# A change to a kernel

A Trainium2 kernel in raw Bass. Each change is traced through the code before it is run; then its result is given, and at the end why.

## The inputs

From the reference program:

~~~python
D_MODEL = 1024
BATCH = 1
SEQ = 256
DEPTH = 2
DEC_BATCH = 8
DEC_SEQ = 4
PAST_LEN = 2048
PAGE_SIZE = 128
MIX_WIDTH = D_MODEL
CONV_WIDTH = MIX_WIDTH // 2
CONV_K = 3
DN_HEADS = 4
DN_HEAD_DIM = (MIX_WIDTH - CONV_WIDTH) // DN_HEADS
DN_WIDTH = DN_HEADS * DN_HEAD_DIM
DN_CONV_K = 4
DN_CHUNK = 64
D_FF = 2816
N_EXPERTS = 8
TOP_K = 2
D_EXPERT = D_FF // 2
N_DENSE = (DEPTH + 1) // 2
N_MOE = DEPTH // 2
DEEPNORM_ALPHA = (2.0 * DEPTH) ** 0.25
DEEPNORM_BETA = (8.0 * DEPTH) ** -0.25
LN_EPS = 1e-5
RMS_EPS = 1e-6
OFF_CB = 0
OFF_CC = OFF_CB + CONV_WIDTH
OFF_CH = OFF_CC + CONV_WIDTH
OFF_QKV = OFF_CH + CONV_WIDTH
OFF_Z = OFF_QKV + 3 * DN_WIDTH
OFF_BETA = OFF_Z + DN_WIDTH
OFF_A = OFF_BETA + DN_HEADS
P_TOTAL = OFF_A + DN_HEADS
kernel_name = 'hymba_conv_gdn_deepnorm_adaln_step'
F32 = jnp.float32
_drawn_inputs = setup_inputs
def setup_inputs(seed: int = 0) -> dict:
    key = jax.random.key(seed)
    ks = jax.random.split(key, 32)
    nrm = jax.random.normal
    d = D_MODEL
    dt = jnp.exp(jax.random.uniform(ks[10], (DEPTH, DN_HEADS), F32, np.log(1e-3), np.log(1e-1)))
    return {
        'x_prompt': nrm(ks[0], (BATCH, SEQ, d), F32),
        'x_sample': nrm(ks[1], (DEC_BATCH, DEC_SEQ, d), F32),
        'state_conv': nrm(ks[2], (DEPTH, DEC_BATCH, CONV_K - 1, CONV_WIDTH), F32),
        'state_dn_conv': nrm(ks[3], (DEPTH, DEC_BATCH, DN_CONV_K - 1, 3 * DN_WIDTH), F32),
        'state_dn': 0.1 * nrm(ks[4], (DEPTH, DEC_BATCH, DN_HEADS, DN_HEAD_DIM, DN_HEAD_DIM), F32),
        'c_prompt': nrm(ks[5], (BATCH, d), F32),
        'c_sample': nrm(ks[6], (DEC_BATCH, d), F32),
        'w_in': nrm(ks[7], (DEPTH, d, P_TOTAL), F32) * d ** -0.5,
        'conv_w': nrm(ks[8], (DEPTH, CONV_K, CONV_WIDTH), F32) * CONV_K ** -0.5,
        'dn_conv_w': nrm(ks[9], (DEPTH, DN_CONV_K, 3 * DN_WIDTH), F32) * DN_CONV_K ** -0.5,
        'a_log': jnp.log(jax.random.uniform(ks[11], (DEPTH, DN_HEADS), F32, 1.0, 16.0)),
        'dt_bias': dt + jnp.log(-jnp.expm1(-dt)),
        'dn_norm_w': 1.0 + 0.02 * nrm(ks[12], (DEPTH, DN_HEAD_DIM), F32),
        'w_out': nrm(ks[13], (DEPTH, MIX_WIDTH, d), F32) * MIX_WIDTH ** -0.5 * DEEPNORM_BETA,
        'w_ada': nrm(ks[14], (DEPTH, d, 6 * d), F32) * d ** -0.5 * 0.2,
        'b_ada': 0.02 * nrm(ks[15], (DEPTH, 6 * d), F32),
        'ln_g': 1.0 + 0.02 * nrm(ks[16], (DEPTH, 2, d), F32),
        'ln_b': 0.02 * nrm(ks[17], (DEPTH, 2, d), F32),
        'w_ff_gate': nrm(ks[18], (N_DENSE, d, D_FF), F32) * d ** -0.5,
        'w_ff_up': nrm(ks[19], (N_DENSE, d, D_FF), F32) * d ** -0.5,
        'w_ff_down': nrm(ks[20], (N_DENSE, D_FF, d), F32) * D_FF ** -0.5 * DEEPNORM_BETA,
        'w_router': nrm(ks[21], (N_MOE, d, N_EXPERTS), F32) * d ** -0.5,
        'b_router': 0.01 * nrm(ks[22], (N_MOE, N_EXPERTS), F32),
        'w_exp_gate': nrm(ks[23], (N_MOE, N_EXPERTS, d, D_EXPERT), F32) * d ** -0.5,
        'w_exp_up': nrm(ks[24], (N_MOE, N_EXPERTS, d, D_EXPERT), F32) * d ** -0.5,
        'w_exp_down': nrm(ks[25], (N_MOE, N_EXPERTS, D_EXPERT, d), F32) * D_EXPERT ** -0.5 * DEEPNORM_BETA,
    }
def setup_inputs(seed=0):
    import zlib
    import numpy as np
    out = dict(_drawn_inputs(seed))
    spreads = {}
    factors = {'dn_norm_w': 7.359, 'b_router': 4.078}
    for name, (base, spread) in spreads.items():
        noise = np.random.default_rng([zlib.crc32(name.encode()), seed]).standard_normal(out[name].shape)
        drawn = base * np.exp(spread * noise) if base else spread * noise
        out[name] = jnp.asarray(drawn.astype(out[name].dtype))
    for name, factor in factors.items():
        out[name] = (out[name] * factor).astype(out[name].dtype)
    return out
~~~

## The kernel

This version passes the check below. Parts that the changes do not touch are left out, as marked.

~~~python
from contextlib import ExitStack
import concourse.bass as bass
from concourse import mybir
F32 = mybir.dt.float32
F32R = mybir.dt.float32r
ALU = mybir.AluOpType
ACT = mybir.ActivationFunctionType
AX_X = mybir.AxisListType.X
P = 128
D = 1024
KT = D // P
NP_ = 256
# ... lines 13 to 15 left out
N = NP_ + NS
DEPTH = 2
# ... lines 18 to 29 left out
NE = 8
DX = FF // 2
XT = DX // P
# ... lines 33 to 42 left out
W_IN = [('k', 8), ('k', 9), ('q', 6), ('q', 7), ('v', 10), ('v', 11),
# ... lines 44 to 49 left out
UNIT = 32
MOVING = 2 * N // UNIT - 1
NSLOT = (NE + MOVING) * UNIT
TT = 96
NTT = N // TT
SETS = 7
PER = P // UNIT
# ... lines 57 to 65 left out
ACT_COPIES = list(range(1, 14, 2))
POOL_COPIES = [8, 14]
DVE_COPIES = [j for j in range(MOVING) if j not in ACT_COPIES + POOL_COPIES]
def width(s):
    return WIDTH[XS[s][1]] if XS[s][0] != 'down' else 512
def set_of(j):
    return NE // PER + j // PER
def order(s):
    return [0, 1, 6, 2, 3, 4, 5] if s == NX - 1 else list(range(SETS))
def set_done(s, t):
    return SETS * s + order(s).index(t) + 1
# ... lines 77 to 83 stand in the diff
for _x in range(6):
    AT7[DOWN0 + 3 + _x // 3, 2 * (_x % 3)] = ('rest', _x % 3, _x // 3)
for _h in range(2):
    for _x in range(2):
        AT7[(DOWN0 + 5, DOWN1 + 6)[_h], 2 * _x] = ('gate', _h, _x)
for _c in range(3):
    AT7[DOWN1 + 2 + _c, 0] = ('out', _c)
IN7 = [('iota',)] + [AT7[_at] for _at in sorted(AT7)]
UG_CUT = (0, NSLOT // 2, NSLOT)
NUG = 2 * KT
ROWS = [min(P, N - c * P) for c in range(3)]
# ... lines 95 to 341 left out
        elif s[0] in ('pt', 'wo') and s[3] == 0:
# ... lines 343 to 417 left out
def rep(ap, at, n):
    a = ap.unsqueeze(at)
    shape = list(a.shape)
    shape[at] = n
    return a.broadcast_to(shape)
def program(nc, ins, outs, steps=None):
    steps = STEPS if steps is None else steps
    with ExitStack() as ctx:
# ... lines 426 to 428 left out
        def S(name):
            if name not in sems:
                sems[name] = ctx.enter_context(nc.semaphore(name))
            return sems[name]
        bank = [ctx.enter_context(nc.psum_tensor(f"bank{i}", [P, 512], F32)) for i in range(8)]
        full = [S(f"bank_full{i}") for i in range(8)]
        read = [S(f"bank_read{i}") for i in range(8)]
# ... lines 436 to 450 left out
        ident = sb("ident", [P, P])
        ones = sb("ones", [P, P])
        tri = sb("tri", [P, P])
# ... lines 454 to 476 left out
        base = nc.sbuf_base
        base = (base + 63) // 64 * 64
# ... lines 479 to 547 left out
        X = nc.alloc_sbuf_tensor_at("X", [P, NU, P], F32, offset=hi_at)
# ... lines 549 to 578 left out
        def at_m(name, off, shape, dt=F32):
            n = 1
            for x in shape[1:]:
                n *= x
            assert mask_at + 4 * (off + n) <= limit, (name, mask_at + 4 * (off + n) - limit)
            return nc.alloc_sbuf_tensor_at(name, shape, dt, offset=mask_at + 4 * off)
# ... lines 585 to 590 left out
        SGX = nc.alloc_sbuf_tensor_at("SGX", [P, SETS - 1, 512], F32, offset=uh_at)
        SGU = nc.alloc_sbuf_tensor_at("SGU", [P, P], F32, offset=uh_at + 4 * (SETS - 1) * 512)
        ZO = nc.alloc_sbuf_tensor_at("ZO", [P, 3, D], F32, offset=uh_at)
# ... lines 594 to 602 stand in the diff
        YL = at_m("YL", o + SETS * 512, [P, SETS, 512], F32R); o += 2 * SETS * 512
# ... lines 604 to 610 stand in the diff
        GSL = at_m("GSL", o, [P, SETS]); o += 8
# ... lines 612 to 617 stand in the diff
        PR = at_m("PR", o, [TT, NTT, NE]); o += NTT * NE
        EQ = at_m("EQ", o, [TT, NTT, NE]); o += NTT * NE
        SELP = at_m("SELP", o, [TT, 2 * NTT + 1, NE]); o += (2 * NTT + 1) * NE
# ... lines 621 to 626 left out
        G12 = at_m("G12", o, [TT, 2 * NTT]); o += 8
# ... lines 628 to 632 left out
        ENDS = at_m("ENDS", o, [TT, NE]); o += NE
        SHIFT = at_m("SHIFT", o, [TT, NE]); o += NE
        FIRST = at_m("FIRST", o, [TT, NE]); o += NE
# ... lines 636 to 641 stand in the diff
        def weights(s, j):
            if j < NE:
                return XW[:, s % RING, j, 0:width(s)]
# ... lines 645 to 660 left out
        def _(sp):
# ... lines 662 to 674 left out
            def step(s, i, base):
# ... lines 676 to 678 left out
                if k == 'start':
                    for c in range(3):
                        rows = min(P, N - c * P)
                        src = ins['x_prompt'][0, c * P:(c + 1) * P, :] if c < 2 else \
                            ins['x_sample'].rearrange("s t d -> (s t) d")
                        sp.dma_start(XIN[0:rows, c, :], src).then_inc(S("x_loaded"), 16)
# ... lines 685 to 750 left out
                elif k == 'moe':
                    w_of = {'gate': ins['w_exp_gate'], 'up': ins['w_exp_up'], 'down': ins['w_exp_down']}
                    for s_, (kind, c, k_) in enumerate(XS):
                        for half in range(2):
# ... lines 755 to 758 left out
                            else:
                                sp.wait_ge(S("x_set"), SETS * (s_ - RING) + 1 + half)
                                sp.wait_ge(S("act_copied"), len(ACT_COPIES) * (s_ - RING + 1))
                                sp.wait_ge(S("dve_copied"), len(DVE_COPIES) * (s_ - RING + 1))
# ... lines 763 to 766 left out
                        if s_ == RING:
                            sp.dma_start(GLB[:, 0, :], ins['ln_g'][l, 1:2, :].broadcast_to([P, D])).then_inc(S("p_loaded"), 16)
                            sp.dma_start(GLB[:, 1, :], ins['ln_b'][l, 1:2, :].broadcast_to([P, D])).then_inc(S("p_loaded"), 16)
            walk(step)
        @block.gpsimd
        def _(pool):
            count = [0]
            def then(ins_):
                count[0] += 1
                ins_.then_inc(S("pool_step"), 1)
                pool.wait_ge(S("pool_step"), count[0])
# ... lines 778 to 841 left out
            pool.wait_ge(S("o_squared"), DEPTH)
            pool.memset(WR[:, :, :], 0.0).then_inc(S("router_cleared"), 1)
            pool.wait_ge(S("units_known"), 1)
            unit = {j: pool.value_load(XID[0:1, j:j + 1], min_val=0, max_val=NE - 1) for j in POOL_COPIES}
            pool.wait_ge(S("nst_stored"), 64 * DEPTH)
            for s_ in range(NX):
                for j in POOL_COPIES:
# ... lines 849 to 852 left out
                    pool.tensor_copy(weights(s_, NE + j).unsqueeze(1),
                                     XW[:, s_ % RING, bass.ds(unit[j], 1), 0:width(s_)]).then_inc(S("pool_copied"), 1)
        @block.tensor
        def _(pe):
# ... lines 857 to 882 left out
            def spin(b, c, n):
                for _ in range(n):
                    pe.matmul(bank[b][:, c:c + P], ones[:, :], ident[:, :], start=True, stop=True)
# ... lines 886 to 916 left out
            def step(s, i, base):
# ... lines 918 to 920 left out
                if k == 'start':
                    pe.wait_ge(S("ident_made"), 1)
                    pe.wait_ge(S("x_loaded"), 48)
                    for d in range(KT):
                        for c in range(3):
                            rows = min(P, N - c * P)
# ... lines 927 to 929 left out
                elif k == 'params':
# ... lines 931 to 936 left out
                    pe.matmul(bank[1][:, 0:16], ones[0:1, :], ROW[0:1, :], start=True, stop=True).then_inc(full[1], 1)
# ... lines 938 to 1022 left out
                elif k == 'wo':
# ... lines 1024 to 1031 left out
                    elif t == 0:
                        wh = hi[half_of(x)][:, :].rearrange("p (k n) -> p k n", k=KT)
                        wl = lo[half_of(x)][:, :].rearrange("p (k n) -> p k n", k=KT)
                        for ds in [W_LOW[0:6]] + [(d,) for d in W_LOW[6:]]:
                            for y in range(2):
                                if y == 1 and ds[0] == W_LOW[0]:
                                    fill(base, 1)
                                for d in ds:
                                    if y == 0:
                                        pe.wait_ge(S("w_split"), KT * l + W_LOW.index(d) + 1)
# ... lines 1042 to 1059 left out
                elif k == 'gc':
# ... lines 1061 to 1067 left out
                    for b, u0, n_ in ((3, 0, 4), (6, 4, 4), (7, 8, 1)):
                        fill(base, b)
                        pe.matmul(bank[b][:, 0:n_ * P], ones[:, :], GU[:, u0:u0 + n_, :], start=True, stop=True).then_inc(full[b], 1)
# ... lines 1071 to 1208 left out
                elif k == 'c2':
# ... lines 1210 to 1222 left out
                    pe.matmul(bank[3][:, 0:P], WQ[:, 1, :], ident[:, :], start=False, stop=True).then_inc(full[3], 1)
# ... lines 1224 to 1314 left out
                elif k == 'moe':
                    fill(base, 7)
                    pe.matmul(bank[7][0:TT, P:2 * P], ones[:, 0:TT], tri[:, :], start=True, stop=True).then_inc(full[7], 1)
# ... lines 1318 to 1351 left out
                    pe.wait_ge(S("router_dve"), ROUTER_DVE.index("sel_made") + 1)
# ... lines 1353 to 1361 left out
                    turn_u(3)
                    for v in range(NUG):
                        d, c0, c1 = v % KT, UG_CUT[v // KT], UG_CUT[v // KT + 1]
# ... lines 1365 to 1371 stand in the diff
                            pe.wait_ge(S("onehot_made"), 2)
                        if 3 <= v < 6:
                            pe.wait_ge(S("uth_made"), 6 if v > 3 else 4)
# ... lines 1375 to 1384 left out
                    def set_waits(s_, t):
# ... lines 1386 to 1388 left out
                        else:
                            pe.wait_ge(S("act_copied"), copied(ACT_COPIES, s_, t))
                            pe.wait_ge(S("dve_copied"), copied(DVE_COPIES, s_, t))
# ... lines 1392 to 1405 left out
                    def unit_set(s_, t):
# ... lines 1407 to 1409 left out
                        for q in range(PER if t < SETS - 1 else width(s_) // P):
                            if t < SETS - 1:
                                u = PER * t + q
                                to, w_ = bank[t][UNIT * q:UNIT * q + UNIT, 0:width(s_)], weights(s_, u)
                            else:
                                u = PER * t
                                to, w_ = bank[t][UNIT * q:UNIT * q + UNIT, 0:P], weights(s_, u)[:, q * P:q * P + P]
# ... lines 1417 to 1440 stand in the diff
                        n_f = WIDTH[c] // P
                        if t == SETS - 1:
                            n_ = UNIT * n_f
                            return pe.transpose(bank[7][:, 0:n_], SGU[0:n_, :], ident[0:n_, 0:n_])
                        for f in range(n_f):
                            mm = pe.transpose(bank[7][:, f * P:f * P + P], SGX[:, t, f * P:f * P + P], ident[:, :])
# ... lines 1447 to 1451 left out
                    def gate_rows(h, x):
                        for j in range(4):
                            g_ = mod[:, l, 5 * KT + 4 * h + j, :]
# ... lines 1455 to 1466 left out
                    for s_ in range(NX):
                        for t in order(s_):
                            unit_set(s_, t)
# ... lines 1470 to 1479 stand in the diff
                                    mm = turn_x(*of)
                                elif what == 'gate':
                                    mm = gate_rows(*of)
                                else:
                                    mm = out(*of)
                                mm.then_inc(full[7], 1)
                    pe.wait_ge(read[7], base[7] + len(IN7))
# ... lines 1487 to 1494 left out
        def _(act):
# ... lines 1496 to 1523 left out
            def step(s, i, base):
# ... lines 1525 to 1527 left out
                if k == 'start':
                    act.wait_ge(S("c_loaded"), 32)
                    act.activation(CSI[:, :], CIN[:, :], ACT.Silu).then_inc(S("c_silu"), 1)
                    for d in range(1, KT, 2):
                        got(base, d)
                        act.copy(xT[:, d, :], bank[d][:, 0:N]).then_inc(read[d], 1)
# ... lines 1534 to 1537 left out
                elif k == 'ada':
                    if ada_ends(l, s[2]):
# ... lines 1540 to 1542 left out
                        act.copy(adas[:, :], bank[4][:, :]).then_inc(read[4], 1)
                elif k == 'nu':
# ... lines 1545 to 1547 left out
                    if which == 2:
                        act.wait_ge(full[7], base[7] + 1)
                        act.copy(IOTA[:, 0:P], bank[7][0:TT, P:2 * P]).then_inc(read[7], 1)
# ... lines 1551 to 1576 left out
                elif k == 'ba':
                    got(base, 7)
                    act.copy(pb[:, 0:N - NS], bank[7][:, 0:NP_])
                    act.copy(pb[:, NP_:NP_ + P].rearrange("p (h t) -> p h t", h=H), rep(bank[7][:, NP_:N], 1, H)).then_inc(read[7], 1)
# ... lines 1581 to 1626 left out
                elif k == 'pt':
                    t = s[3]
                    b = t
                    if k == 'pt':
                        what, blk_ = W_IN[s[2]]
# ... lines 1632 to 1644 left out
                        elif what == 'c':
                            got(base, b)
                            act.wait_ge(read[t], base[t])
                            act.copy(CTM[:, t, :], bank[b][:, 0:N]).then_inc(read[b], 1)
# ... lines 1649 to 1682 left out
                elif k == 'st_out':
                    q = s[2]
                    got(base, 5)
                    act.copy(NST2[:, :] if q == 2 else NST[:, q * 512:q * 512 + 512], bank[5][0:27, :]).then_inc(read[5], 1)
# ... lines 1687 to 1704 left out
                elif k == 'mt':
                    for q, b in enumerate((2, 3, 6)):
# ... lines 1707 to 1709 left out
                        act.copy(MT[:, us, :], bank[b][:, 0:w_]).then_inc(read[b], 1)
                elif k == 'wt':
# ... lines 1712 to 1715 left out
                    act.copy(WM[:, :, :, 0:NT], bank[3][:, 0:P].rearrange("p (h q t) -> p h q t", h=H, q=NSEQ)).then_inc(read[3], 1)
                elif k == 'c0':
                    got(base, 7)
                    act.copy(OT[:, :, 0:P], bank[7][:, :].rearrange("p (h t) -> p h t", h=H)).then_inc(read[7], 1)
                elif k == 'c2':
                    got(base, 7)
                    act.copy(OT[:, :, P:NP_], bank[7][:, :].rearrange("p (h t) -> p h t", h=H)).then_inc(read[7], 1)
# ... lines 1723 to 1733 left out
                elif k == 'cs_out':
                    got(base, 6)
                    act.copy(NSC[:, :], bank[6][0:18, :]).then_inc(read[6], 1)
# ... lines 1737 to 1793 left out
                elif k == 'moe':
                    act.wait_ge(S("router_pe"), ROUTER_PE.index("logits_made") + 1)
                    act.copy(pb[:, 0:N], bank[6][:, 0:N]).then_inc(S("logits_copied"), 1)
                    def ut_hi(x):
                        act.wait_ge(S("ut_full"), x + 1)
                        v = slice(x // NTT * 512, x // NTT * 512 + 512)
                        act.copy(UTH[:, x % NTT, v], bank[x][0:TT, :]).then_inc(S("uth_made"), 1)
                    for x in range(3):
                        ut_hi(x)
                    act.wait_ge(S("router_dve"), ROUTER_DVE.index("logits_shifted") + 1)
# ... lines 1804 to 1808 left out
                    act.wait_ge(S("nst_stored"), 64 * DEPTH)
                    unit = {}
                    def copy(s_, j):
                        act.copy(weights(s_, NE + j).unsqueeze(1),
                                 XW[:, s_ % RING, bass.ds(unit[j], 1), 0:width(s_)]).then_inc(S("act_copied"), 1)
                    for v in range(0, NUG, 2):
# ... lines 1815 to 1828 stand in the diff
                        kind, c, k_ = XS[s_]
                        w_ = width(s_)
                        for t in order(s_):
                            if k_ == LASTK[kind] and kind == 'gate':
                                act.wait_ge(S("x_set"), set_done(s_, t))
                                dst, src = (SGX[:, t, 0:w_], bank[t][:, 0:w_]) if t < SETS - 1 else \
                                    (SGU[0:w_ // PER, :], bank[t][0:w_ // PER, 0:P])
                                act.activation(dst, src, ACT.Silu).then_inc(S("gate_read"), 1)
# ... lines 1837 to 1842 stand in the diff
                                    act.activation(YH[:, t, :], ZT[:, :], ACT.Copy).then_inc(S("yh_made"), 1)
                            js = [j for j in ACT_COPIES if set_of(j) == t]
                            if js and s_ + 1 < NX:
# ... lines 1846 to 1848 left out
                                for j in js:
                                    copy(s_ + 1, j)
                            if (s_, t) not in AT7:
                                continue
# ... lines 1853 to 1859 stand in the diff
                                n_f = WIDTH[x] // P
                                n_ = P if y < SETS - 1 else UNIT
                                act.copy(HX[:, 4 * x:4 * x + n_f, y * P:y * P + n_],
                                         bank[7][:, 0:n_f * n_].rearrange("p (f w) -> p f w", f=n_f)).then_inc(read[7], 1)
                                act.wait_ge(read[7], base[7] + IN7.index(AT7[s_, t]) + 1)
                                act.nop().then_inc(S("h_turned"), 1)
                            elif what == 'rest':
                                read7(AT7[s_, t])
                                x, h = of
                                act.copy(ZO[0:ROWS[x], x, 512 * h:512 * h + 512], bank[7][0:ROWS[x], :]).then_inc(read[7], 1)
                            elif what == 'gate':
                                read7(AT7[s_, t])
                                n_ = (P, NS)[of[1]]
                                act.copy(GT[0:n_, of[1], :], bank[7][0:n_, :]).then_inc(read[7], 1)
                    exps()
                    for c in range(3):
# ... lines 1876 to 1878 left out
                        act.wait_ge(S("ln_rstd"), 2 * DEPTH - 1 + 2 * c + 1)
# ... lines 1880 to 1888 left out
        def _(dve):
            count = [0]
            count_u = [0]
            def then(ins_):
                count[0] += 1
                ins_.then_inc(S("dve_step"), 1)
                dve.wait_ge(S("dve_step"), count[0])
# ... lines 1896 to 1908 left out
            def centre(q):
                v = xT[:, 2 * q:2 * q + 2, :]
                dve.tensor_tensor(v, v, rep(LNM[:, :], 1, 2), ALU.subtract).then_inc(S("norm_dve"), 1)
            def make_u(U, fac, add, q, wide=True):
# ... lines 1913 to 1915 left out
                dve.tensor_tensor(v, xs, rep(fac[:, d, 1:], 3, NT), ALU.mult).then_inc(S("u_scaled"), 1)
# ... lines 1917 to 1921 left out
                dve.tensor_tensor(v, v, rep(add[:, d, 1:], 3, NT), ALU.add).then_inc(S("u_made"), 1)
# ... lines 1923 to 1933 left out
            def u_low(l, q):
                dve.wait_ge(S("uh_made"), QTR * l + q + 1)
                v = slice(2 * q, 2 * q + 2)
                dve.tensor_tensor(UL[:, v, :], U32[:, v, :], UH[:, v, :].bitcast(F32), ALU.subtract).then_inc(S("u_split"), 1)
            def w_low(l, d, x):
                dve.wait_ge(S("w_hi"), KT * l + W_HI.index(d) + 1)
                dve.tensor_tensor(WIL[:, d, :], x, WIH[:, d, :].bitcast(F32), ALU.subtract).then_inc(S("w_split"), 1)
            def low(n, m, r, b):
# ... lines 1942 to 1944 left out
                dve.tensor_tensor(lo[s_][:, 0:cols], raw[:, (n + b) % RAW, 0:cols],
                                  hi[s_][:, 0:cols].bitcast(F32), ALU.subtract).then_inc(S("lo_made"), 1)
# ... lines 1947 to 1951 left out
            def step(s, i, base):
# ... lines 1953 to 2026 left out
                elif k in ('pt', 'wo'):
# ... lines 2028 to 2045 left out
                    else:
                        what, blk_ = W_IN[s[2]]
# ... lines 2048 to 2151 left out
                elif k == 'ul':
                    dve.wait_ge(S("u_hi_made"), 2 * l + 2)
                    dve.wait_ge(full[1], TILE_FULL[l, 6, 1])
                    for h in range(2):
                        dve.tensor_tensor(UL[:, 4 * h:4 * h + 4, :], UM[:, 4 * h:4 * h + 4, :], UH2[h][:, :, :].bitcast(F32),
                                          ALU.subtract).then_inc(S("u_low_made"), 1)
                elif k == 'ts':
# ... lines 2159 to 2162 left out
                    dve.tensor_tensor(part(lo_x[slot][:, :]), part(raw[:, slot, :]), home[HOMES[j]][:, :, :].bitcast(F32),
                                      ALU.subtract).then_inc(S("tile_split"), 1)
# ... lines 2165 to 2194 left out
                elif k == 'tm':
# ... lines 2196 to 2199 left out
                    dve.tensor_tensor(TTm[:, :, :], rep(ident[:, :], 1, NU), TTm[:, :, :], ALU.subtract).then_inc(S("t_made"), 1)
# ... lines 2201 to 2204 left out
                elif k == 'Y' and s[3] == 'C':
                    got(base, 5)
                    dve.tensor_tensor(TTm[:, DEC, :], TTm[:, DEC, :], bank[5][:, 0:P], ALU.subtract).then_inc(read[5], 1)
                    dve.wait_ge(read[5], base[5] + 1)
                elif k == 'X' and s[2] < 32:
                    for b, v in diagonal(s[3]):
                        got(base, b)
                        dve.tensor_tensor(X[v, 0:DEC, v], bank[b][v, 0:32 * DEC].rearrange("p (u t) -> p u t", u=DEC),
                                          rep(lev[s[2]][v, v], 1, DEC), ALU.mult).then_inc(read[b], 1)
                    for b, _ in diagonal(s[3]):
                        dve.wait_ge(read[b], base[b] + 1)
                elif k == 'Y' and s[2] < 32:
                    for b, v in diagonal(s[3]):
                        got(base, b)
                        both = Tboth[v, :, 0:DEC, v]
                        dve.tensor_tensor(both, both, bank[b][v, :].rearrange("p (x u t) -> p x u t", x=2, u=DEC),
                                          ALU.subtract).then_inc(read[b], 1)
# ... lines 2222 to 2235 left out
                elif k == 'Y':
                    b, bt, us = GRP[s[3]]
                    n_ = len(us)
                    if s[2] >= 32:
                        for to, up, down in corners(s[2]):
# ... lines 2241 to 2247 left out
                            dve.tensor_tensor(v, v, src(up), ALU.subtract).then_inc(read[b], 1)
# ... lines 2249 to 2261 left out
                elif k == 'c1':
# ... lines 2263 to 2266 left out
                    dve.tensor_tensor(V[:, DEC, :], bank[3][:, 0:P], WQ[:, 0, :], ALU.subtract).then_inc(read[3], 1)
# ... lines 2268 to 2307 left out
                elif k == 'lnm':
                    which = 2 * l + s[2]
                    o_ = which * KT
                    g_, b_ = pT[:, 1, o_:o_ + KT], pT[:, 1, 32 + o_:32 + o_ + KT]
# ... lines 2312 to 2322 left out
                    dve.tensor_scalar(LNM[:, :], bank[6][:, 0:N], 1.0 / D, None, ALU.mult).then_inc(S("norm_dve"), 1)
# ... lines 2324 to 2329 left out
                    dve.scalar_tensor_tensor(LNR[:, :], bank[7][:, 0:N], 1.0 / D, MSQ[:, :], ALU.mult,
                                             ALU.subtract).then_inc(S("norm_dve"), 1)
# ... lines 2332 to 2334 left out
                elif k == 'nu':
                    which = 2 * l + s[2]
                    s2 = (which + 1) % 2
                    dve.wait_ge(S("norm_dve"), norm_count(NORM_DVE, which, "centre2"))
# ... lines 2339 to 2347 stand in the diff
                    U_ = UM if s2 == 0 else U32
                    def make(q):
                        dve.wait_ge(S("norm_dve"), norm_count(NORM_DVE, which, f"scale{q}"))
# ... lines 2351 to 2370 left out
                elif k == 'ffn':
                    dve.wait_ge(S("sd_stored"), 16)
                    dve.wait_ge(S("sp_stored"), 16)
                    def finish(r, c):
# ... lines 2375 to 2387 left out
                        dve.tensor_tensor(HL[:, bass.ds(j * 2, 2), :], HF[:, :, :], HH[:, bass.ds(j * 2, 2), :].bitcast(F32),
                                          ALU.subtract).then_inc(S("h_split"), 1)
# ... lines 2390 to 2419 left out
                elif k == 'moe':
# ... lines 2421 to 2430 left out
                    dve.wait_ge(S("router_pe"), ROUTER_PE.index("logits_turned") + 1)
# ... lines 2432 to 2440 left out
                    dve.tensor_tensor(PR[:, :, :], lg, rep(top, 2, NE), ALU.subtract).then_inc(S("router_dve"), 1)
# ... lines 2442 to 2445 left out
                    dve.nop().then_inc(S("router_dve"), 1)
                    def ut_lo(x):
                        dve.wait_ge(S("uth_made"), x + 1)
# ... lines 2449 to 2454 stand in the diff
                    place = bank[6][0:TT, 4 * NE:7 * NE].rearrange("p (c j) -> p c j", c=NTT)
                    then(dve.tensor_tensor(TMP8[:, :, :], rep(bank[6][0:TT, 7 * NE:8 * NE], 2, NE),
                                           rep(IOTA[:, UNIT - 1:NE * UNIT:UNIT], 1, NE), ALU.is_gt))
                    then(dve.tensor_reduce(UNITS[:, :], TMP8[:, :, :], AX_X, ALU.add))
                    then(dve.tensor_tensor(TMP8[:, :, :], rep(UNITS[:, :], 1, NE), BEFORE[:, :, :], ALU.mult))
# ... lines 2460 to 2468 left out
                    def onehot(v):
# ... lines 2470 to 2475 left out
                        op.then_inc(S("onehot_made"), 1)
                    onehot(slice(UG_CUT[0], UG_CUT[1]))
                    ut_lo(1)
                    ut_lo(2)
                    ut_lo(3)
                    ut_lo(4)
# ... lines 2482 to 2487 stand in the diff
                    then(dve.tensor_reduce(XIDF[:, :], TMPX[:, :, :], AX_X, ALU.add))
                    dve.tensor_scalar(XID[:, :], XIDF[:, :], NE - 1.0, None, ALU.min).then_inc(S("units_known"), 1)
                    def gates():
                        dve.wait_ge(S("router_exp"), 1)
                        then(dve.tensor_tensor(PR[:, :, :], PR[:, :, :], SEL[:, :, :], ALU.mult))
                        then(dve.tensor_reduce(top, PR[:, :, :], AX_X, ALU.add))
                        then(dve.reciprocal(top, top))
                        then(dve.tensor_tensor(PR[:, :, :], PR[:, :, :], rep(top, 2, NE), ALU.mult))
# ... lines 2496 to 2507 stand in the diff
                    dve.wait_ge(S("nst_stored"), 64 * DEPTH)
                    x_loaded(dve, 0, 0)
                    x_loaded(dve, 0, 1)
                    for v in range(1, NUG, 2):
# ... lines 2512 to 2521 stand in the diff
                        r_ = ROWS[c]
                        dve.tensor_tensor(ZT[0:r_, :], bank[b][0:r_, :], GT[0:r_, c // 2, :], ALU.mult).then_inc(signal, 1)
                        dve.wait_ge(signal, n_)
                        then(dve.tensor_tensor(ZO[0:r_, c, v], ZT[0:r_, :], ZO[0:r_, c, v], ALU.add))
                        return dve.bn_stats(BS[0:r_, c, h, :], ZO[0:r_, c, v])
                    for s_ in range(NX):
                        kind, c, k_ = XS[s_]
                        w_ = width(s_)
                        for t in order(s_):
# ... lines 2531 to 2536 left out
                            elif k_ == LASTK[kind] and kind == 'down':
                                if t < SETS - 1:
                                    dve.wait_ge(S("yh_made"), SETS * c + order(s_).index(t) + 1)
                                    dve.scalar_tensor_tensor(YL[:, t, :], bank[t][:, :], GSL[:, t:t + 1], YH[:, t, :].bitcast(F32),
                                                             ALU.mult, ALU.subtract).then_inc(S("yl_made"), 1)
                                else:
# ... lines 2543 to 2546 left out
                                    dve.wait_ge(S("yh_made"), SETS * c + order(s_).index(t) + 1)
                                    dve.tensor_tensor(YL[:, t, :], ZT[:, :], YH[:, t, :].bitcast(F32),
                                                      ALU.subtract).then_inc(S("yl_made"), 1)
                            js = [j for j in DVE_COPIES if set_of(j) == t]
                            if js and s_ + 1 < NX:
# ... lines 2552 to 2554 left out
                                for j in js:
                                    copy(s_ + 1, j)
# ... lines 2557 to 2570 stand in the diff
                    def centred(c):
                        rows = ROWS[c]
                        dve.wait_ge(S("y_made"), c + 1)
                        then(dve.scalar_tensor_tensor(ZO[0:rows, c, :], ZO[0:rows, c, :], MV[0:rows, c, 0:1],
                                                      GLB[0:rows, 0, :], ALU.subtract, ALU.mult))
                    def closed(c):
                        rows = ROWS[c]
                        dve.wait_ge(S("ln_rstd"), 2 * DEPTH - 1 + 2 * c + 2)
# ... lines 2579 to 2611 left out
~~~

## The check

Each version is built for the chip and then run in the instruction-level simulator with its race detector on. The run must end, and the outputs must be finite and agree with the reference within bounds. A version can fail by a data race, a semaphore race, a deadlock, NaN or inf, wrong values, a read of memory that it has not written, or a refusal by the build. The simulator fills memory that was never written with NaN and refuses most reads of bytes that still belong to an earlier tile. The race detector takes semaphore waits and drains, with what follows from them, as order. Queue order serves between TensorE's matmuls and transposes, except in the row-tile case below; on another engine it does not order a compute instruction's write after an earlier compute instruction's read, whatever the distance. It also counts as data races, when nothing orders them, two engines on one PSUM bank and 32-partition quadrant, reads included; two matmuls from different row tiles of one tiling mode into one bank and quadrant; and two Pool instructions in which different Q7 cores both read or both write the same 16 partitions, the cores being counted from each operand's start partition. A wait on an engine's compute instruction covers its earlier compute instructions. Most reads of SBUF or PSUM bytes last written under another tensor's name are refused, padding included.

## Change 1, to the kernel above

~~~diff
--- before.py
+++ after.py
@@ -77,7 +77,6 @@
 def copied(js, s, t):
     return len(js) * s + sum(set_of(j) <= t for j in js)
 AT7 = {(2, t): ('mask', t) for t in range(SETS)}
-AT7[3, 0] = ('share',)
 for _c in range(len(WIDTH)):
     for _t, _at in enumerate(((1, 0), (1, 2), (1, 4), (1, 6), (2, 1), (2, 3), (2, 5))):
         AT7[2 * KT * (_c + 1) + _at[0], _at[1]] = ('turn', _c, _t)
@@ -594,9 +593,9 @@
         GT = nc.alloc_sbuf_tensor_at("GT", [P, 2, 512], F32, offset=uh_at + 4 * 3 * D)
         UTH = at_m("UTH", 0, [TT, NTT, D], F32R)
         UTL = at_m("UTL", NTT * D, [TT, NTT, D], F32R)
-        OH = at_m("OH", 2 * NTT * D, [TT, NTT, NSLOT], F32R)
+        OH = at_m("OH", 2 * NTT * D, [TT, NTT, NSLOT + P - UNIT], F32R)
         HX = at_m("HX", 0, [P, XT, NSLOT])
-        o = XT * NSLOT
+        o = max(XT * NSLOT, 2 * NTT * D + NTT * (NSLOT + P - UNIT))
         CPU = at_m("CPU", o, [P, 512]); o += 512
         UG = at_m("UG", o, [P, KT, NSLOT])
         YH = at_m("YH", o, [P, SETS, 512], F32R)
@@ -604,7 +603,7 @@
         assert KT * NSLOT <= 2 * SETS * 512
         ST = at_m("ST", o, [P, SETS, N], F32R); o += SETS * N
         GLB = at_m("GLB", o, [P, 2, D]); o += 2 * D
-        ZT = at_m("ZT", o, [P, 512]); o += 512 + 256
+        ZT = at_m("ZT", o, [P, 512]); o += 512 + 224
         BS = at_m("BS", o, [P, 3, 2, 6]); o += 40
         MV = at_m("MV", o, [P, 3, 2]); o += 8
         RS = at_m("RS", o, [P, 3]); o += 8
@@ -612,6 +611,8 @@
         OWN = at_m("OWN", o, [P, SETS]); o += 8
         MASK4 = at_m("MASK4", o, [P, PER]); o += 8
         M2 = at_m("M2", o, [TT, NTT, 3]); o += 16
+        G3 = at_m("G3", o, [P, SETS, 3]); o += 24
+        GQ = at_m("GQ", o, [P, SETS, 6 * NTT]); o += 6 * NTT * SETS + 2
         o = max(o, (221280 - mask_at) // 4)
         IOTA = at_m("IOTA", o, [TT, NSLOT]); o += NSLOT
         IDX = at_m("IDX", o, [P, NE]); o += NE
@@ -636,6 +637,7 @@
         BEYOND = at_m("BEYOND", o, [TT, NE]); o += NE
         TMPX = at_m("TMPX", o, [TT, MOVING, NE]); o += MOVING * NE
         XIDF = at_m("XIDF", o, [TT, MOVING]); o += MOVING + 7
+        IDM = at_m("IDM", o, [TT, NTT, TT + 6], F32R); o += NTT * (TT + 6) + 6
         GSEQ = at_m("GSEQ", o, [P, KT, NS]); o += KT * NS
         XID = at_m("XID", o, [TT, MOVING], mybir.dt.int32); o += MOVING + 7
         block = ctx.enter_context(nc.Block())
@@ -1365,7 +1367,7 @@
                         if v == 0:
                             pe.wait_ge(S("uth_made"), 1)
                             pe.wait_ge(S("utl_made"), 1)
-                            spin(0, 0, 4)
+                            spin(0, 0, 30)
                             pe.wait_ge(S("uth_made"), 3)
                             pe.wait_ge(S("onehot_made"), 1)
                         elif v == KT:
@@ -1417,24 +1419,13 @@
                             mm = pe.matmul(to, x_[:, k_, UNIT * u:UNIT * u + UNIT], w_, start=(k_ == 0), stop=(k_ == LASTK[kind]))
                         mm.then_inc(S("x_set"), 1)
                     def mask(t):
+                        if t == 0:
+                            pe.wait_ge(S("share_made"), 1)
+                        else:
+                            pe.wait_ge(S("share_read"), t)
                         for c in range(NTT):
-                            if t < SETS - 1:
-                                mm = pe.transpose(bank[7][:, c * TT:c * TT + TT], OH[:, c, t * P:t * P + P].bitcast(F32), ident[0:TT, 0:TT])
-                                continue
-                            for q in range(PER):
-                                mm = pe.matmul(bank[7][UNIT * q:UNIT * q + UNIT, c * TT:c * TT + TT],
-                                               OH[:, c, t * P:t * P + UNIT].bitcast(F32), ident[0:TT, 0:TT], start=True, stop=True)
-                        return mm
-                    def share():
-                        pe.wait_ge(S("share_made"), 1)
-                        for t in range(SETS):
-                            for q in range(1 if t < SETS - 1 else PER):
-                                rows, at_ = (slice(0, P), slice(t * P, t * P + P)) if t < SETS - 1 else \
-                                    (slice(UNIT * q, UNIT * q + UNIT), slice(t * P, t * P + UNIT))
-                                for c in range(NTT):
-                                    pe.matmul(bank[7][rows, 4 * t:4 * t + 3], OH[:, c, at_].bitcast(F32), M2[:, c, :],
-                                              start=(c == 0), stop=(c == NTT - 1))
-                                mm = pe.matmul(bank[7][rows, 4 * t + 3:4 * t + 4], IOTA[0:1, at_], ones[0:1, 0:1], start=True, stop=True)
+                            mm = pe.matmul(bank[7][:, c * (TT + 6):c * (TT + 6) + TT + 6], OH[:, c, t * P:t * P + P], IDM[:, c, :],
+                                           start=True, stop=True)
                         return mm
                     def turn_h(c, t):
                         pe.wait_ge(S("up_read"), SETS * c + t + 1)
@@ -1470,10 +1461,10 @@
                             if (s_, t) in AT7:
                                 what, *of = AT7[s_, t]
                                 pe.wait_ge(read[7], base[7] + IN7.index(AT7[s_, t]))
+                                if AT7[s_, t] == ('turn', 0, 0):
+                                    pe.wait_ge(S("share_read"), SETS)
                                 if what == 'mask':
                                     mm = mask(*of)
-                                elif what == 'share':
-                                    mm = share()
                                 elif what == 'turn':
                                     mm = turn_h(*of)
                                 elif what == 'rest':
@@ -1815,14 +1806,13 @@
                         act.wait_ge(S("ug_full"), v + 1)
                         c0, c1 = UG_CUT[v // KT], UG_CUT[v // KT + 1]
                         act.copy(UG[:, v % KT, c0:c1], bank[v % 6][:, 0:c1 - c0]).then_inc(S("ug_read_act"), 1)
-                        if v == 0:
+                        if v == 2:
                             act.wait_ge(S("units_known"), 1)
-                            for j in ACT_COPIES:
-                                unit[j] = act.value_load(XID[0:1, j:j + 1], min_val=0, max_val=NE - 1)
                             x_loaded(act, 0, 0)
                             x_loaded(act, 0, 1)
-                        if v // 2 < len(ACT_COPIES):
-                            copy(0, ACT_COPIES[v // 2])
+                        for j in ACT_COPIES[v // 2 - 1:v // 2] if v else ():
+                            unit[j] = act.value_load(XID[0:1, j:j + 1], min_val=0, max_val=NE - 1)
+                            copy(0, j)
                     def read7(what):
                         act.wait_ge(full[7], base[7] + IN7.index(what) + 1)
                     for s_ in range(NX):
@@ -1837,6 +1827,7 @@
                             elif k_ == LASTK[kind] and kind == 'down':
                                 if t < SETS - 1:
                                     act.wait_ge(S("x_set"), set_done(s_, t))
+                                    act.wait_ge(S("gsl_made"), 1)
                                     act.activation(YH[:, t, :], bank[t][:, :], ACT.Copy, scale=GSL[:, t:t + 1]).then_inc(S("yh_made"), 1)
                                 else:
                                     act.wait_ge(S("spread"), c + 1)
@@ -1853,7 +1844,8 @@
                             what, *of = AT7[s_, t]
                             if what == 'mask':
                                 read7(AT7[s_, t])
-                                act.copy(ST[:, of[0], :], bank[7][:, 0:N]).then_inc(read[7], 1)
+                                act.copy(ST[:, of[0], :].rearrange("p (c w) -> p c w", c=NTT),
+                                         bank[7][:, 0:NTT * (TT + 6)].rearrange("p (c w) -> p c w", c=NTT)[:, :, 0:TT]).then_inc(read[7], 1)
                             elif what == 'turn':
                                 read7(AT7[s_, t])
                                 x, y = of
@@ -2339,9 +2331,6 @@
                     dve.wait_ge(S("ln_rstd"), which + 1)
                     if s2 == 1:
                         dve.wait_ge(S("nsc_stored"), 32 * (l + 1))
-                        if l == 1:
-                            dve.wait_ge(S("sd_stored"), 32)
-                            dve.wait_ge(S("sp_stored"), 32)
                     def scale(q):
                         v = xT[:, 2 * q:2 * q + 2, :]
                         dve.tensor_tensor(v, v, rep(LNR[:, :], 1, 2), ALU.mult).then_inc(S("norm_dve"), 1)
@@ -2449,6 +2438,8 @@
                         v = slice(x // NTT * 512, x // NTT * 512 + 512)
                         dve.tensor_tensor(UTL[:, x % NTT, v], bank[x][0:TT, :], UTH[:, x % NTT, v].bitcast(F32),
                                           ALU.subtract).then_inc(S("utl_made"), 1)
+                    dve.wait_ge(S("sd_stored"), 16 * DEPTH)
+                    dve.wait_ge(S("sp_stored"), 16 * DEPTH)
                     ut_lo(0)
                     then(dve.tensor_scalar(IOTA[:, 2 * P:4 * P], IOTA[:, 0:2 * P], float(2 * P), None, ALU.add))
                     dve.wait_ge(S("router_pe"), ROUTER_PE.index("placed") + 1)
@@ -2482,6 +2473,9 @@
                     ut_lo(5)
                     then(dve.tensor_scalar(IOTA[:, 4 * P:NSLOT], IOTA[:, 0:NSLOT - 4 * P], float(4 * P), None, ALU.add))
                     onehot(slice(UG_CUT[1], UG_CUT[2]))
+                    dve.wait_ge(S("onehot_made"), 2)
+                    dve.tensor_copy(OH[:, :, NSLOT:].rearrange("p c (q w) -> p c q w", w=UNIT),
+                                    rep(OH[:, :, NSLOT - UNIT:NSLOT].bitcast(F32), 2, PER - 1))
                     then(dve.scalar_tensor_tensor(ENDS[:, :], UNITS[:, :], float(UNIT), AHEAD[:, :], ALU.mult, ALU.add))
                     then(dve.tensor_tensor(TMPX[:, :, :], rep(ENDS[:, :], 1, MOVING),
                                            rep(IOTA[:, UNIT - 1:MOVING * UNIT:UNIT], 2, NE), ALU.is_lt))
@@ -2496,12 +2490,24 @@
                         picked(G12[:, :], PR[:, :, :])
                         dve.tensor_copy(M2[:, :, 0], S12[:, 0:NTT])
                         dve.tensor_tensor(M2[:, :, 1], G12[:, 0:NTT], G12[:, NTT:2 * NTT], ALU.subtract)
-                        dve.tensor_copy(M2[:, :, 2], G12[:, NTT:2 * NTT]).then_inc(S("share_made"), 1)
+                        then(dve.tensor_copy(M2[:, :, 2], G12[:, NTT:2 * NTT]))
+                        dve.tensor_copy(IDM[:, :, 0:TT], rep(ident[0:TT, 0:TT], 1, NTT))
+                        then(dve.tensor_copy(IDM[:, :, TT:TT + 3], M2[:, :, :]))
+                        dve.tensor_tensor(IDM[:, :, TT + 3:TT + 6], M2[:, :, :], IDM[:, :, TT:TT + 3].bitcast(F32),
+                                          ALU.subtract).then_inc(S("share_made"), 1)
                         dve.tensor_copy(GSEQ[:, :, :].rearrange("p k (s t) -> p k s t", t=NT),
                                         rep(mod[:, l, 5 * KT:6 * KT, 1:], 3, NT))
+                        then(dve.tensor_reduce(OWN[:, 0:1], tri[:, :], AX_X, ALU.add))
+                        for t in range(1, SETS - 1):
+                            dve.tensor_scalar(OWN[:, t:t + 1], OWN[:, 0:1], -1.0, t * P + P + 1.0, ALU.mult, ALU.add)
+                        for q in range(PER):
+                            op = dve.tensor_scalar(OWN[UNIT * q:UNIT * q + UNIT, SETS - 1:SETS], OWN[UNIT * q:UNIT * q + UNIT, 0:1],
+                                                   -1.0, NSLOT - UNIT + P - UNIT * q + 1.0, ALU.mult, ALU.add)
+                        then(op)
+                        dve.tensor_scalar(OWN[:, 0:1], OWN[:, 0:1], -1.0, P + 1.0, ALU.mult, ALU.add)
                         then(dve.tensor_reduce(MASK4[:, :], ident[:, :].rearrange("p (q j) -> p q j", q=PER), AX_X, ALU.add))
                     dve.wait_ge(S("units_known"), 1)
-                    unit = {j: dve.value_load(XID[0:1, j:j + 1], min_val=0, max_val=NE - 1) for j in DVE_COPIES}
+                    unit = {}
                     def copy(s_, j):
                         dve.tensor_copy(weights(s_, NE + j).unsqueeze(1),
                                         XW[:, s_ % RING, bass.ds(unit[j], 1), 0:width(s_)]).then_inc(S("dve_copied"), 1)
@@ -2512,10 +2518,10 @@
                         dve.wait_ge(S("ug_full"), v + 1)
                         c0, c1 = UG_CUT[v // KT], UG_CUT[v // KT + 1]
                         dve.tensor_copy(UG[:, v % KT, c0:c1], bank[v % 6][:, 0:c1 - c0]).then_inc(S("ug_read_dve"), 1)
-                        copy(0, DVE_COPIES[v // 2])
                         if v == 3:
                             gates()
-                    for j in DVE_COPIES[NUG // 2:]:
+                        j = DVE_COPIES[v // 2]
+                        unit[j] = dve.value_load(XID[0:1, j:j + 1], min_val=0, max_val=NE - 1)
                         copy(0, j)
                     def mixed(b, c, h, signal, n_):
                         v = slice(512 * h, 512 * h + 512)
@@ -2557,14 +2563,17 @@
                             if (s_, t) not in AT7:
                                 continue
                             what, *of = AT7[s_, t]
-                            if what == 'share':
+                            if what == 'mask':
                                 dve.wait_ge(full[7], base[7] + IN7.index(AT7[s_, t]) + 1)
-                                g_ = bank[7][:, 0:4 * SETS].rearrange("p (t x) -> p t x", x=4)
-                                dve.tensor_copy(OWN[:, :], g_[:, :, 3])
-                                then(dve.tensor_copy(GSL[:, :], g_[:, :, 2]))
-                                then(dve.tensor_tensor(OWN[:, :], OWN[:, :], g_[:, :, 0], ALU.is_equal))
-                                then(dve.tensor_tensor(OWN[:, :], OWN[:, :], g_[:, :, 1], ALU.mult))
-                                dve.tensor_tensor(GSL[:, :], GSL[:, :], OWN[:, :], ALU.add).then_inc(read[7], 1)
+                                dve.tensor_copy(GQ[:, t, :].rearrange("p (c x) -> p c x", c=NTT),
+                                                bank[7][:, 0:NTT * (TT + 6)].rearrange("p (c w) -> p c w", c=NTT)[:, :, TT:]).then_inc(
+                                                    S("share_read"), 1)
+                                if t == SETS - 1:
+                                    dve.wait_ge(S("share_read"), SETS)
+                                    then(dve.tensor_reduce(G3[:, :, :], GQ[:, :, :].rearrange("p t (c x) -> p t x c", x=3), AX_X, ALU.add))
+                                    then(dve.tensor_tensor(OWN[:, :], OWN[:, :], G3[:, :, 0], ALU.is_equal))
+                                    then(dve.tensor_tensor(OWN[:, :], OWN[:, :], G3[:, :, 1], ALU.mult))
+                                    dve.tensor_tensor(GSL[:, :], G3[:, :, 2], OWN[:, :], ALU.add).then_inc(S("gsl_made"), 1)
                             elif what == 'out':
                                 dve.wait_ge(full[7], base[7] + IN7.index(AT7[s_, t]) + 1)
                                 then(mixed(7, of[0], 0, read[7], base[7] + IN7.index(AT7[s_, t]) + 1))
~~~

### Trace

1. Hunks in order.
- `AT7[3, 0] = ('share',)` goes; `IN7` is one shorter.
- `OH` widens to `NSLOT + P - UNIT`; `o` becomes a `max`; `ZT` padding shrinks by 32; `G3`, `GQ`, `IDM` (F32R) are new.
- PE: `spin(0, 0, 30)`; `mask` becomes three F32R matmuls into `bank[7]`, waiting on `share_made`/`share_read`; `share` goes; `('turn', 0, 0)` waits `share_read >= SETS`.
- ACT: `value_load` moves next to each copy; `gsl_made` wait; the mask copy becomes strided.
- DVE: the `sd_stored`/`sp_stored` waits move from `nu` to `moe`; a copy fills the `OH` tail; `gates()` builds `IDM` and `OWN`; `value_load` moves; at each mask DVE reads `bank[7]` into `GQ`, then forms `G3`, `GSL`.

2. Constants. `N` = 256 + 32 = 288, `MOVING` = 576/32 − 1 = 17, `NSLOT` = 25·32 = 800, `NTT` = 3, `PER` = 4, `XT` = 11. `ACT_COPIES` = 1, 3, …, 13 (7); `DVE_COPIES` = 0, 2, 4, 6, 10, 12, 15, 16 (8); with 2 on Pool that is 17.

3. Layout. `OH` is [96, 3, 896], from 6144 to 6144 + 2688 = 8832. `HX` ends at 8800, so `o` = 8832, 32 more; `ZT`'s padding returns those 32. `G3` needs 21 of 24, `GQ` 126 of 128, `IDM` 306 of 312. Growth is at most 464 words, 1856 bytes; `limit` and `mask_at` are left out, so no total can be formed.

4. ACT copy loop. v = 0: no copy. v = 2: waits, then `ACT_COPIES[0:1]` = 1. v = 8: `[3:4]` = 7. v = 14: `[6:7]` = 13. Seven copies, matching `len(ACT_COPIES)`; each `unit[j]` is loaded before use. DVE: v = 1, 3, …, 15 gives indices 0…7, all eight of `DVE_COPIES`, after `dve.wait_ge(S("units_known"), 1)`. Counts agree.

5. The `OH` tail. Does the copy read finished columns? `dve.wait_ge(S("onehot_made"), 2)` precedes it. It writes columns 800…895 as three repeats of 768…799, shape [96, 3, 3, 32] on both sides. It carries no increment, but `share_made` comes from a later DVE instruction, and a wait covers earlier ones; `mask(0)` waits on it. `mask(6)` reads 768…895, in bounds and written under `OH`.

6. `IDM`. Columns 0…95 come from `ident`, 96…98 from `M2` after the `then` on `M2[:, :, 2]`, 99…101 after the `then` on 96…98; the last write increments `share_made`. All 102 columns are written before `mask(0)`. The matmul has K = 96, M = 128, N = 102, both operands F32R, output columns 0…305 of one bank. Each has `start=True`; as the Trainium skill, "PSUM — Partial Sum Buffer", states, that clears bits and not data, so the three blocks survive. What width an F32R matmul accepts the Trainium skill does not say; this stays open as a build risk.

7. `OWN`. The reduce of `tri` is waited by `then`; columns 1…6 read column 0; `then(op)` precedes the overwrite of column 0, and the `then` on `MASK4` covers it. For t = 1 the value is 257 − rowsum; with rowsum = 128 − p that is 129 + p, and for t = 6, q = 1, p = 32: 800 − 32 + 128 − 32 + 1 − 96 = 769. Both fit a 1-based slot number. The fill of `tri` is left out.

8. PE against the readers of `bank[7]`. `IN7` = iota (0), mask 0…6 (1…7), turn (0, 0) at 8. With b = `base[7]`: `mask(0)` waits `read[7] >= b+1` and `share_made >= 1`, then raises `full[7]` to b+2. `mask(3)` waits `read[7] >= b+4` (ACT's copy of mask 2) and `share_read >= 3` (DVE's copy of mask 2). `('turn', 0, 0)` waits `read[7] >= b+8` and `share_read >= 7`. Every rewrite of the bank follows both readers.

9. ACT against DVE on `bank[7]`. Are the two readers of one mask ordered? For t = 0, ACT runs `read7`, that is `act.wait_ge(full[7], b+2)`, then `act.copy(ST[:, 0, :]…, bank[7][:, 0:306]…[:, :, 0:TT])`. DVE runs `dve.wait_ge(full[7], base[7] + IN7.index(AT7[s_, t]) + 1)`, also b+2, then `dve.tensor_copy(GQ[:, t, :]…, bank[7]…[:, :, TT:])`. Both read all 128 partitions, so all four quadrants; ACT columns 0…95, 102…197, 204…299, DVE columns 96…101, 198…203, 300…305. ACT increments `read[7]`, which DVE does not await here; DVE increments `share_read`, which only PE and DVE await.

10. Does any other wait link them? At s_ = 2 the printed DVE loop holds the `LASTK` branches and the copies for s_ + 1. With `2 * KT * (_c + 1)` as the chunk stride, the first last-k step lies well after s_ = 2, so those branches are idle. The waits before `copy(s_ + 1, j)` are left out on both engines. For t = 0 and t = 1, `set_of(j)` = 2 + j//4 ≥ 2, so `js` is empty on both engines and those waits do not run. At (2, 0) nothing lies between the end of s_ = 1 and the mask read on either engine. ACT's read cannot precede `full[7]` = b+2, and DVE waits for nothing issued after it. In the passing code the `share` read had its own `IN7` turn, so ACT and DVE never held the bank together. The check counts two engines on one bank and quadrant as a race, reads included, and the Trainium skill, "PSUM — Partial Sum Buffer", reports the collision for a ScalarE read with a VectorE read even on disjoint columns. The pair is unordered at t = 0 and again at t = 1.

11. `GSL`. At t = 6 `dve.wait_ge(S("share_read"), SETS)` orders the `G3` reduce; 18 columns split as c = 6, x = 3, adding high and low parts over three chunks. ACT waits `gsl_made >= 1` before using `GSL` as scale; DVE's `YL` use follows `yh_made`, which follows that wait.

12. Moved waits. `sd_stored`/`sp_stored` at 16·2 = 32 now stand before `ut_lo(0)`. Between `nu` at l = 1 and that point DVE's writes lose them; which bytes the stores read is left out, as are PE's users of `bank[0]` around the longer `spin`.

13. Deadlock? `gates()` runs at v = 3, needing `router_exp` and `ug_full >= 4`, both before PE's s_ loop; of PE's work DVE needs only earlier work to reach (2, t). No cycle appears in the printed lines.

14. Weighing. The unordered ACT and DVE reads of `bank[7]` at mask 0 hold on every schedule, since both hang on the same `full[7]` value with no link. The moved store waits could only give an earlier race of the same kind. A build refusal over space or the 102-wide F32R matmul would come first but is merely possible. The version is expected to fail with a data race, a PSUM bank conflict.

Verdict before the run: it fails with a data race (chance of passing: 6 in 100).

### Result

The version failed with a data race.

~~~text
PsumBankConflict: PSUM bank conflict (core 0): Activation READ(bank7) and the earlier DVE READ(bank7) both use PSUM bank 7, partitions 0-31, and nothing orders them: the earlier instruction is DVE instruction #929 and engine Activation is only synchronized with DVE instructions through #920.
Prior Instruction I-15624 : DVE TensorCopy wait:S[bank_full7]>=54 out=[dt.float32@GQ_154_set:[[126, 128], [1, 18]]] in=[dt.float32@bank7_set+96:[[512, 128], [102, 3], [1, 6]]]  update:S[share_read]++1
Current Instruction I-11992 : ACT TensorCopy wait:S[bank_full7]>=54 out=[dt.float32r@ST_143_set:[[2016, 128], [1, 288]]] in=[dt.float32@bank7_set:[[512, 128], [102, 3], [1, 96]]]  update:S[bank_read7]++1
~~~

## Trying a fix

Steps 9 and 10 found it: the `ST` copy (I-11992, ACT) and the `GQ` copy (I-15624, DVE #929) both wait only `bank_full7` >= 54; ACT knows DVE through #920. DVE needs to wait for ACT's `read[7]` increment at every mask.

~~~diff
--- before.py
+++ after.py
@@ -2565,5 +2565,5 @@
                             what, *of = AT7[s_, t]
                             if what == 'mask':
-                                dve.wait_ge(full[7], base[7] + IN7.index(AT7[s_, t]) + 1)
+                                dve.wait_ge(read[7], base[7] + IN7.index(AT7[s_, t]) + 1)
                                 dve.tensor_copy(GQ[:, t, :].rearrange("p (c x) -> p c x", c=NTT),
                                                 bank[7][:, 0:NTT * (TT + 6)].rearrange("p (c w) -> p c w", c=NTT)[:, :, TT:]).then_inc(
~~~

ACT's increment puts its read before DVE's and carries PE's write with it. The next mask waits for `share_read`, and the first turn for all seven, so no rewrite overtakes DVE and no later `read[7]` increment precedes its wait. PE already needed both readers, so a deadlock is unlikely. The printed layout is unchanged. The remaining risk is a later fault in `GSL`, the masks, or bytes guarded by left-out lines; a pass is favoured. Chance of passing: 84 in 100.

The patched version passed the check.

The patched version passed the check; it was not run on a chip. The patch cures the fault: at each mask the DVE read now starts only after ACT's. That gives up the overlap of those two reads, which the rule on one bank and quadrant forbids anyway. The order could also be made the other way, by a wait of ACT on `share_read` before its mask copy; that was not run. The moved store waits and the longer `spin` passed with the rest, and no run tested either alone.

## Why change 1 failed

Two engines on one PSUM bank and quadrant must be ordered, reads included; the rule comes from the message and the check. Before the change, ACT's mask copy was the only reader of its turn, and DVE's `share` read had a turn of its own.

A chip would be exposed too (not run): the Trainium skill, "PSUM — Partial Sum Buffer", reports a collision error and wrong data for such overlapping reads.

The trace in hindsight. Steps 9 and 10 decided it, and they hold. One sentence of step 6 is false: the Trainium skill, "TensorE: Matmul & The Clock Gate", gives a limit of 512 moving columns for all dtypes, and 102 lies within it. Step 7 guessed the row sums of `tri`; step 10 inferred the first last-k step from the stride, with `XS` and `LASTK` left out; step 12 rested on left-out lines. The build and run settle the space doubt of step 3 and the 102-wide F32R matmul of step 6 for the builder. The patched version keeps the moved store waits, `spin(0, 0, 30)` and the `OWN` arithmetic, so the simulator finds no fault in them there.

To carry over. When a change adds a second engine as reader of one PSUM bank and 32-partition quadrant, check that the two readers are ordered against each other, not only against the matmul that fills the bank; waiting on the same "full" count leaves them concurrent, and disjoint columns in one bank and quadrant do not help.
